# A change to a kernel

A Trainium2 kernel in raw Bass. Each change is traced through the code before it is run; then its result is given, and at the end why.

## The inputs

From the reference program:

~~~python
D_MODEL = 2048
BATCH = 1
SEQ = 512
DEPTH = 2
N_EVEN = (DEPTH + 1) // 2
N_ODD = DEPTH // 2
RMS_EPS = 1e-6
DA_HEADS = 8
DA_QK_DIM = 64
DA_V_DIM = 2 * DA_QK_DIM
DA_WIDTH = DA_HEADS * DA_V_DIM
DA_QK_WIDTH = DA_HEADS * 2 * DA_QK_DIM
DA_QBLOCK = 128
GD_HEADS = 8
GD_DK = 128
GD_DV = 128
GD_WIDTH = GD_HEADS * GD_DV
GD_QKV = 2 * GD_HEADS * GD_DK + GD_WIDTH
GD_CONV = 4
GD_CHUNK = 64
EVEN_MIX = DA_WIDTH + GD_WIDTH
EV_A_END = 2 * DA_QK_WIDTH + 2 * DA_WIDTH
EV_SPLITS = (DA_QK_WIDTH, 2 * DA_QK_WIDTH, 2 * DA_QK_WIDTH + DA_WIDTH, EV_A_END, EV_A_END + GD_QKV, EV_A_END + GD_QKV + GD_WIDTH, EV_A_END + GD_QKV + GD_WIDTH + GD_HEADS)
EVEN_IN = EV_A_END + GD_QKV + GD_WIDTH + 2 * GD_HEADS
SW_HEADS = 32
SW_KV_HEADS = 4
SW_GROUP = SW_HEADS // SW_KV_HEADS
SW_HEAD_DIM = 64
SW_WIDTH = SW_HEADS * SW_HEAD_DIM
SW_KV_WIDTH = SW_KV_HEADS * SW_HEAD_DIM
SW_WINDOW = 128
ODD_SPLITS = (SW_WIDTH, SW_WIDTH + SW_KV_WIDTH, SW_WIDTH + 2 * SW_KV_WIDTH)
def setup_inputs(seed: int = 0) -> dict:
    key = jax.random.key(seed)
    ks = jax.random.split(key, 21)
    f32 = jnp.float32
    d = D_MODEL
    def nrm(k, shape, s):
        return jax.random.normal(k, shape, f32) * s
    dt = jnp.exp(jax.random.uniform(ks[14], (N_EVEN, GD_HEADS), f32, math.log(1e-3), math.log(1e-1)))
    return {
        'x': nrm(ks[0], (BATCH, SEQ, d), 1.0),
        'c': nrm(ks[1], (BATCH, d), 1.0),
        'norm_w': 1.0 + nrm(ks[2], (DEPTH, d), 0.02),
        'ada_w': nrm(ks[3], (DEPTH, d, 3 * d), 0.5 * d ** -0.5),
        'ada_b': nrm(ks[4], (DEPTH, 3 * d), 0.02),
        'ev_w_in': nrm(ks[5], (N_EVEN, d, EVEN_IN), d ** -0.5),
        'ev_w_out': nrm(ks[6], (N_EVEN, EVEN_MIX, d), EVEN_MIX ** -0.5),
        'ev_lam_q1': nrm(ks[7], (N_EVEN, DA_QK_DIM), 0.1),
        'ev_lam_k1': nrm(ks[8], (N_EVEN, DA_QK_DIM), 0.1),
        'ev_lam_q2': nrm(ks[9], (N_EVEN, DA_QK_DIM), 0.1),
        'ev_lam_k2': nrm(ks[10], (N_EVEN, DA_QK_DIM), 0.1),
        'ev_diff_norm': 1.0 + nrm(ks[11], (N_EVEN, DA_V_DIM), 0.02),
        'ev_conv_w': nrm(ks[12], (N_EVEN, GD_CONV, GD_QKV), GD_CONV ** -0.5),
        'ev_A_log': jnp.log(jax.random.uniform(ks[13], (N_EVEN, GD_HEADS), f32, 1.0, 16.0)),
        'ev_dt_bias': dt + jnp.log(-jnp.expm1(-dt)),
        'ev_delta_norm': 1.0 + nrm(ks[15], (N_EVEN, GD_DV), 0.02),
        'od_w_in': nrm(ks[16], (N_ODD, d, ODD_IN), d ** -0.5),
        'od_w_out': nrm(ks[17], (N_ODD, SW_WIDTH, d), SW_WIDTH ** -0.5),
        'od_sinks': nrm(ks[18], (N_ODD, SW_HEADS), 0.5),
        'final_norm_w': 1.0 + nrm(ks[19], (d,), 0.02),
    }
def setup_inputs(seed=0):
    import zlib
    import numpy as np
    out = dict(_drawn_inputs(seed))
    spreads = {}
    factors = {'norm_w': 8.0,
     'ada_b': 3.316,
     'ev_lam_q1': 64.0,
     'ev_lam_k1': 64.0,
     'ev_lam_q2': 8.0,
     'ev_lam_k2': 8.0,
     'ev_diff_norm': 8.0,
     'ev_A_log': 3.03,
     'ev_delta_norm': 8.0,
     'od_sinks': 64.0,
     'final_norm_w': 8.382}
    for name, (base, spread) in spreads.items():
        noise = np.random.default_rng([zlib.crc32(name.encode()), seed]).standard_normal(out[name].shape)
        drawn = base * np.exp(spread * noise) if base else spread * noise
        out[name] = jnp.asarray(drawn.astype(out[name].dtype))
    for name, factor in factors.items():
        out[name] = (out[name] * factor).astype(out[name].dtype)
    return out
~~~

## The kernel

This version passes the check below. Parts that the changes do not touch are left out, as marked.

~~~python
from contextlib import ExitStack
import numpy as np
import concourse.bass as bass
from concourse import mybir
F32 = mybir.dt.float32
F32R = mybir.dt.float32r
ALU = mybir.AluOpType
ACT = mybir.ActivationFunctionType
AX = mybir.AxisListType.X
P = 128
D = 2048
T = 512
# ... lines 13 to 21 left out
N_EARLY = 5
# ... lines 23 to 28 left out
CONST_PARTS = [("ident", 128), ("ones", 128), ("tri", 128), ("lev", 5 * 32), ("neg", 128),
               ("id32", 32), ("quad", 2), ("dist0", 512), ("slope0", 8), ("slope1", 32), ("sel", 2), ("part", 64), ("spread", 128), ("nbias", 2)]
# ... lines 31 to 41 left out
def constants():
# ... lines 43 to 45 left out
    c["ones"] = np.ones((P, P))
# ... lines 47 to 61 left out
    c["spread"] = np.broadcast_to(p[:, None] % 32 == 0, (P, P))
# ... lines 63 to 72 left out
def build(nc, t, debug=None):
    ctx = ExitStack()
    with ctx:
        def sb(name, shape, dt=F32, where=ctx):
            return where.enter_context(nc.sbuf_tensor(name, shape, dt))
        def sem(name):
            return ctx.enter_context(nc.semaphore(name))
        mov_hi = sb("mov_hi", [P, KC * T], F32R)
        mov_lo = sb("mov_lo", [P, KC * T], F32R)
        res = sb("res", [P, KC * T])
# ... lines 83 to 86 left out
        ADA_W = 512
        ada_t = sb("ada_t", [P, 4 * ADA_W])
        ada_acc = sb("ada_acc", [P, ADA_W])
# ... lines 90 to 93 left out
        silu_c = sb("silu_c", [P, KC])
# ... lines 95 to 105 left out
        def con(name, rows=slice(0, P)):
            a, w = CONST_AT[name]
            return const[rows, a:a + w]
        ident = con("ident")
        ones = con("ones")
        ph = ExitStack()
        x_in = [sb(f"x_in{i}", [P, 4 * ADA_W], where=ph) for i in range(2)]
# ... lines 113 to 116 left out
        ada_row = sb("ada_row", [P, ADA_W], where=ph)
        ada_x = sb("ada_x", [P, 4 * ADA_W], where=ph)
        ada_q = [ada_t[:], x_in[0][:], x_in[1][:], ada_x[:]]
# ... lines 120 to 141 left out
        S = sb("S", [P, P], where=l0)
# ... lines 143 to 190 left out
        SA0, SA1, TR, OA, GO, GW = bank[2:8]
# ... lines 192 to 194 left out
        w_pack, w_early, ada_first, ada_late = t["w_pack"], t["w_early"], t["ada_first"], t["ada_late"]
        in_par = sem("in_par")
        in_const = sem("in_const")
        in_x = [sem(f"in_x{q}") for q in range(4)]
        tanh_c = sem("tanh_c")
        silu_c_ok = sem("silu_c_ok")
# ... lines 201 to 206 left out
        hn_ok = sem("hn_ok")
        hi_ok = sem("hi_ok")
        lo_ok = sem("lo_ok")
        modA_ok = sem("modA_ok")
        in_ada_p = [sem(f"in_ada_p{i}") for i in range(4)]
# ... lines 212 to 217 stand in the diff
        ada_col_out = sem("ada_col_out")
        in_ada = [sem(f"in_ada{i}") for i in range(2)]
        ada_used = sem("ada_used")
        ada_sum = sem("ada_sum")
        ada_out = sem("ada_out")
# ... lines 223 to 226 left out
        v_step = sem("v_step")
# ... lines 228 to 329 left out
        def wait(eng, s, v):
            if v > 0:
                eng.wait_ge(s, v)
# ... lines 333 to 355 left out
        lev = lambda l: con("lev")[:, 32 * l:32 * l + 32].unsqueeze(1).to_broadcast([P, 4, 32])
# ... lines 357 to 363 left out
        def silu_n(h, k):
            early = h < N_EARLY
            return N_EARLY + 5 * h - min(h, N_EARLY) + {"before": 0, "k": 1, "q": 2, "z3": 2 if early else 3, "v": 3 if early else 4,
                                                        "z7": 4 if early else 5}[k]
# ... lines 368 to 387 left out
        SC1 = ((SA0, SA1), (GW, OA))
# ... lines 389 to 399 left out
        def _(sp):
            sp.dma_start(params[:], t["params"]).then_inc(in_par, 16)
            sp.dma_start(const[:], t["consts0"]).then_inc(in_par, 16)
            sp.dma_start(res[:, 0:4 * T], t["x_t"][0]).then_inc(in_x[0], 16)
            def load_w(it, m, n0):
                if it * m + n0 < 2:
                    sp.wait_ge(wle_ok, 7 + n0)
                wait(sp, w_lo_ok, it * (4 * m) + 4 * (n0 - 1))
# ... lines 408 to 435 stand in the diff
            def head_loads(h):
                for c in range(NC0):
                    if (h, c) in AT0 and not (c == 0 and h == 0):
                        load_w(0, 0, AT0[h, c] + 1)
                    ada_pair(8 * h + c)
                    if c == 3 and h == 0:
                        sp.wait_ge(grow_ok, 1)
                        sp.dma_start(g_spill[:, :], kd[0:NH0, :]).then_inc(g_spilled, 16)
                        sp.wait_ge(g_spilled, 16)
                    if c == 5 and h < NH0 - 1:
                        sp.wait_ge(qg_ok, h + 1)
                        sp.dma_start(gB[:], g_spill[h + 1:h + 2, :].to_broadcast([P, T])).then_inc(in_g, 16)
            for h in range(NH0):
                head_loads(h)
            def out_loads(i, n0, nxt, xr_, base, last, ahead=0):
                for c in range(2):
                    wait(sp, res_ok, i * 2 + (base + c - 1))
                    n = 2 * i + c
                    sp.dma_start(xr_[c][:, 0:T], x_spill[n] if base else t["x_t"][n // 4, :, n % 4 * T:n % 4 * T + T])\
# ... lines 455 to 460 left out
            def out_stores(i):
                for c in range(2):
                    sp.wait_ge(res_ok, i * 2 + (c + 1))
                    sp.dma_start(x_spill[bass.ds(i * 2 + c, 1), :, :].rearrange("a p t -> (a p) t"),
                                 res[:, bass.ds(i * (2 * T) + c * T, T)]).then_inc(spilled, 16)
# ... lines 466 to 469 left out
            sp.wait_ge(dy_ok, NH0)
# ... lines 471 to 480 left out
            sp.dma_start(dist1[:], t["consts1"]).then_inc(in_kv, 16)
            load_w(0, 0, N_L1)
            for c in range(2):
                sp.wait_ge(kvf_ok, c + 1)
                sp.dma_start(k_spill[c * P:(c + 1) * P, :], kv_f[:]).then_inc(k_out, 16)
                sp.wait_ge(k_out, 16 * (c + 1))
            sp.wait_ge(k_out, 32)
            def group_loads(g):
                for c in range(1, 9):
                    if c == 2:
                        wait(sp, s1_ok, g * GH)
                        for r in range(2):
                            sp.dma_start(kcur[R[r], P:P + T],
# ... lines 494 to 499 left out
            sp.wait_ge(spilled, 16 * 16)
            load_w(0, 2, N_OUT1 + 1)
            load_w(0, 2, N_OUT1 + 2)
            sp.wait_ge(y1_ok, 4 * NG1)
# ... lines 504 to 507 left out
            def store(p, a, b):
                t0, t1 = PARTS[p]
                sp.dma_start(t["out"][:, KC * t0 + a * (t1 - t0):KC * t0 + b * (t1 - t0)], out_part(p, a, b)).then_inc(stored, 16)
            for p in range(2):
                for n, (a, b) in enumerate(OUT_D):
                    sp.wait_ge(fo_ok, p * (KC - N_POOL) + b - N_POOL)
                    store(p, a, b)
                    sp.wait_ge(po_ok, p * N_POOL + OUT_P[n][1])
                    store(p, *OUT_P[n])
            sp.wait_ge(stored, 2 * 16 * (len(OUT_D) + len(OUT_P)))
        @block.tensor
        def _(pe):
            mm = nc.tensor.matmul
            def proj_slot(n0, m, it, s, free=None, first=None, order=range(KC), done=None):
# ... lines 522 to 526 left out
                elif order is LATE:
                    pe.wait_ge(w_lo_ok, 4 * n0 + max(order[2 * s], order[2 * s + 1]) // 4 + 1)
                elif s % 2 == 0:
# ... lines 530 to 535 left out
                    mm(PJ[r], w_hi[r][:, ks], mov_hi[:, kt], start=(j == 0), stop=False)
                    mm(PJ[r], w_hi[r][:, ks], mov_lo[:, kt], start=False, stop=False)
                    ins = mm(PJ[r], w_lo[r][:, ks], mov_hi[:, kt], start=False, stop=(j == KC - 1))
                if s == SLOTS - 1:
                    ins.then_inc(proj, 1)
                if done is not None:
# ... lines 542 to 558 stand in the diff
                if part == 0:
                    pe.wait_ge(wle_ok, e + 1)
                if part % 2 == 0:
                    pe.wait_ge(lo_ok, k + 1)
                kt = slice(k * T, k * T + T)
                for b in range(part % 2 * 3, part % 2 * 3 + 3):
                    ks = slice((kk * NB_E + b) * P, (kk * NB_E + b) * P + P)
                    mm(EARLY[b], w_hi[e % 2][:, ks], mov_hi[:, kt], start=(k == 0), stop=False)
                    mm(EARLY[b], w_hi[e % 2][:, ks], mov_lo[:, kt], start=False, stop=False)
                    ins = mm(EARLY[b], w_lo[e % 2][:, ks], mov_hi[:, kt], start=False, stop=(k == KC - 1))
                    if k == KC - 1 or (part == 3 and b == NB_E - 1):
                        ins.then_inc(proj_e, 1)
            pe.wait_ge(in_par, 32)
            pe.wait_ge(zero_ok, 1)
            mm(GW, ada_row[:, 0:P], ada_row[:], start=True, stop=True)
            pe.wait_ge(silu_c_ok, 1)
            for e in range(8):
                if e == 1:
                    pe.wait_ge(sqx_ok, KC - 1)
                    mm(OA, ones, sqx[:], start=True, stop=True).then_inc(ss_k, 1)
# ... lines 579 to 590 stand in the diff
                early(7, part)
            def gates_turn():
                pe.wait_ge(ba_sb, 1)
                pe.wait_ge(silu_ok, 4)
                for i in range(TT):
                    ins = nc.tensor.transpose(TR[:, i * P:i * P + P], ba_f[:, i * P:i * P + P], ident)
                ins.then_inc(ba_up, 1)
            def gates_sums():
                pe.wait_ge(gates_ok, 1)
                g_all = gate_g[:].rearrange("p t h -> p (t h)")
                for j, m in enumerate((con("tri"), sums[:, 0:P], sums[:, P:2 * P], ones, sums[:, 2 * P:3 * P])):
                    mm(OA[:, 32 * j:32 * j + 32], m, g_all, start=True, stop=True)
                for i in range(TT):
                    ins = mm(TR[0:NH0, i * P:i * P + P], gate_g[:, i, :], con("tri"), start=True, stop=True)
                ins.then_inc(gsum, 1)
            def all_sums(before, h):
# ... lines 607 to 611 left out
                for q, buf in enumerate((tmpK, tmpQ, tA, pa[1])):
                    if (h, before)[q // 2] is not None:
                        ins = mm(SA0[Q[q], :], con("part")[:, 32 * (q // 2):32 * (q // 2) + 32], buf[:], start=True, stop=True,
                                 tile_position=(0, 32 * q))
                ins.then_inc(sums_ok, 1)
            def all_spread(before, h):
# ... lines 618 to 621 left out
                for q, out in enumerate((SA0, SA1, TR, GW)):
                    if (h, before)[q // 2] is not None:
                        ins = mm(out, con("spread", Q[q]), tmpK[Q[q], :], start=True, stop=True, tile_position=(32 * q, 0))
                ins.then_inc(spread_ok, 1)
            def g_rows():
                pe.wait_ge(gB_ok, 1)
                for i in range(TT):
                    ins = mm(GW[:, i * P:i * P + P], gB[:, i * P:i * P + P], con("tri"), start=True, stop=True)
# ... lines 630 to 637 left out
            def k_tokens(h):
                wait(pe, grn_ok, h)
# ... lines 640 to 648 left out
            def blocks(out_ap, lhs, rhs):
                for i in range(TT):
                    for q in range(4):
                        c = slice(32 * i, 32 * i + 32)
                        ins = mm(out_ap[Q[q], c], lhs(q, i, c), rhs(q, i, c), start=True, stop=True, tile_position=(32 * q, 32 * q))
# ... lines 654 to 656 left out
            def inverse_first(h):
                settle()
                pe.wait_ge(xt0_ok, h + 1)
                blocks(SA0[:, P:2 * P], lambda q, i, c: XX[Q[q], 1, c], lambda q, i, c: con("id32", Q[q])).then_inc(x1_ok, 1)
# ... lines 661 to 671 left out
            def last_y(h):
                settle()
                pe.wait_ge(xlast_ok, h + 1)
                for i in range(TT):
                    for q in (0, 2):
                        c = slice(32 * i, 32 * i + 32)
                        ins = mm(SA0[Q[q + 1], c], MT[Q[q], i, 32:64], XX[Q[q], 0, c], start=True, stop=True,
                                 tile_position=(32 * q, 32 * q + 32))
                ins.then_inc(y_ok, 1)
            def last_z(h):
                settle()
                pe.wait_ge(yev_ok[5], h + 1)
                for i in range(TT):
                    c = slice(32 * i, 32 * i + 32)
                    for q in (0, 2):
                        mm(SA1[Q[q], P + 32 * i:P + 32 * i + 32], Y[Q[q + 1], c], XX[Q[q + 1], 1, c], start=True, stop=True,
                           tile_position=(32 * q + 32, 32 * q))
                for i in range(TT):
                    c = slice(32 * i, 32 * i + 32)
                    ins = mm(SA1[Q[1], c], XX[Q[1], 1, c], Y[Q[1], c], start=True, stop=True, tile_position=(32, 32))
# ... lines 692 to 719 left out
            def scan_a(h, c):
                pe.wait_ge(S_ok, h * 3 + c)
                mm(GW[:, 0:P], WT[:, c, :], S[:], start=True, stop=True).then_inc(ws_ok, 1)
            def scan_b(h, c):
                cc = slice(c * P, c * P + P)
                if c == 0:
                    wait(pe, gy_ok, h)
# ... lines 727 to 733 left out
                if c < TT - 1:
                    ins = mm(GW[:, P:2 * P], kd[:, cc], new, start=True, stop=True)
# ... lines 736 to 761 left out
            def values(h):
                pe.wait_ge(ATev_ok, h * 4 + 4)
                pe.wait_ge(ada_out, h + 1)
                for b in range(TT):
                    for j in range(b + 1):
                        a = (b * (b + 1) // 2 + j) * P
                        ins = mm(OA[:, b * P:b * P + P], vtok[:, j, :], AT[:, a:a + P], start=(j == 0), stop=(j == b))
                ins.then_inc(pv_ok, 1)
            def ada_stage(b, out):
                pe.wait_ge(ada_used, 16 * (b + 1))
                wait(pe, ada_out, b)
                for j in range(4):
                    for q in range(4):
                        ins = mm(out[Q[q], j:j + 1], ada_acc[:, j * P + 32 * q:j * P + 32 * q + 32], ones[:, 0:1], start=True, stop=True,
                                 tile_position=(0, 32 * q))
                ins.then_inc(ada_sum, 1)
            def head_ada(h):
# ... lines 779 to 782 left out
                ada_stage(h, OA)
# ... lines 784 to 838 left out
            def row_sums(stage, osq_):
                pe.wait_ge(acc_ok, (KC - 2) * (stage + 1))
                mm(TR, ones, (sqa0, sqa1)[stage][:], start=True, stop=False)
                if stage == 0:
                    ada_stage(B_OUT0 + 3, OA)
                pe.wait_ge(osq_ok, KC * (stage + 1))
                mm(TR, ones, osq_[1][:], start=False, stop=True).then_inc(oss_ok, 1)
            def out_chunks(i, n0, base, first, last, osq_):
                for c in range(2):
# ... lines 848 to 853 left out
                    if n % 4 == 3 and n < KC - 1:
                        ada_stage(B_OUT0 + n // 4, OA)
# ... lines 856 to 877 left out
            def scores1(g, w):
# ... lines 879 to 882 left out
                wait(pe, t1_ok, 16 * g + 4 * w)
                wait(pe, ev1_ok, g * GH + 2 * w)
                for n in range(4):
                    for half_ in range(2):
                        q0, k0 = n * P + 64 * half_, n % 2 * 256 + 64 * half_
                        for r in range(2):
                            ins = mm(SC1[n // 2][r][R[half_], k0:k0 + 192], q1[R[r], w * T + q0:w * T + q0 + 64],
                                     kcur[R[r], q0:q0 + 192], start=True, stop=True, tile_position=(64 * r, 64 * half_))
                    if n % 2 == 1:
                        ins.then_inc(s1_ok, 1)
            def turn1(g, u):
                pe.wait_ge(r1_ok, g * GH + u + 1)
                wait(pe, ev1_ok, g * GH + u - 1)
                if u == 6:
                    pe.wait_ge(ada_out, B_L1 + g + 1)
                for n in range(4):
                    ins = nc.tensor.transpose((TR, OA)[u % 2][:, n * P:n * P + P], pr[u % 2][:, n * P:n * P + P], ident)
# ... lines 900 to 969 left out
            def part_sum(p, c):
                t0, t1 = PARTS[p]
                if c == 0:
                    pe.wait_ge(acc_ok, 2 * KC - 5)
                    mm((TR, OA)[p][:, t0:t1], ones, sqa1[:, t0:t1], start=True, stop=False)
                pe.wait_ge(sq_part, 2 * p + c + 1)
                ins = mm((TR, OA)[p][:, t0:t1], ones, osq2[c][:, t0:t1], start=False, stop=(c == 1))
# ... lines 977 to 993 left out
        def _(act):
            f = nc.scalar.activation
            step = Chain(act, a_step)
            def split_hi(n0, m, it, q):
                r = w_ring(n0)
                if q == 0:
# ... lines 1000 to 1002 left out
                    wait(act, proj, it * m + (n0 - 1))
                c = slice(q * 4 * P, q * 4 * P + 4 * P)
                f(w_hi[r][:, c], w_raw[r][:, c], ACT.Copy).then_inc(w_hi_ok, 1)
            act.wait_ge(in_par, 32)
            f(silu_c[:], cols[:, 0:KC], ACT.Tanh, scale=0.5).then_inc(tanh_c, 1)
            nc.scalar.preload_act_table_set("natural_log_exp_and_others")
            for k in range(KC):
                if k >= 3:
                    act.wait_ge(sqx_ok, k - 2)
                if k % 4 == 0:
                    act.wait_ge(in_x[k // 4], 16)
                f(sq[k % 2][:] if k > 0 else sqx[:], res[:, k * T:k * T + T], ACT.Square).then_inc(sq_ok, 1)
# ... lines 1015 to 1017 left out
            def affine(k, A, B, buf):
                act.wait_ge(hn_ok, k + 1)
                step(f(buf, buf, ACT.Identity, scale=A, bias=B))
                f(mov_hi[:, k * T:k * T + T], buf, ACT.Copy).then_inc(hi_ok, 1)
            act.wait_ge(ss_k, 1)
            rstd(rstd0[:], OA, 1.0 / D).then_inc(rstd_ok, 1)
            act.wait_ge(gsteps, 1)
            f(small[:, 8:10], small[:, 8:10], ACT.Exp)
            f(small[:, 16:24], alog, ACT.Exp).then_inc(gsteps_a, 1)
            def early_hi(e):
# ... lines 1028 to 1039 stand in the diff
                    affine(k, modA[:, k:k + 1], mod[:, k:k + 1], (hh + sq)[k % 4][:])
            for q in range(4):
                split_hi(0, 0, 0, q)
            act.wait_ge(proj_e, 8)
            f(ba_f[:], PJ[0], ACT.Copy).then_inc(ba_sb, 1)
            act.wait_ge(lo_ok, KC)
# ... lines 1046 to 1053 left out
            def gates_b():
                act.wait_ge(gsteps, 3)
                for j, dst in ((1, c_kg), (2, c_kd)):
                    f(dst[:].rearrange("p t h -> p (t h)"), OA[:, 32 * j:32 * j + 32], ACT.Exp)
                f(egl[:].rearrange("p t h -> p (t h)"), OA[:, 96:128], ACT.Exp).then_inc(gsteps_a, 1)
            def to_raw(h, i):
# ... lines 1060 to 1063 left out
                f(raw[:, 3:3 + T], PJ[w_ring(n0)], ACT.Copy).then_inc(raw_in, 1)
# ... lines 1065 to 1077 left out
            def aqk_out(h, i):
                n0 = AT0[h, 4 + i]
                act.wait_ge(proj, n0 + 1)
                f((aq, ak)[i][:], PJ[w_ring(n0)], ACT.Copy, scale=(0.125, 1.0)[i]).then_inc(aqk_ok, 1)
            def decays(h):
                act.wait_ge(dT_ok, h + 1)
                f(pa[0][:], pa[0][:], ACT.Exp).then_inc(dec_ok, 1)
                for i in range(TT):
                    rows = (GW if h == 0 else gB)[:, i * P:i * P + P]
                    ins = f(gB[:, i * P:i * P + P], rows, ACT.Exp, bias=first_sum[:, i, h:h + 1])
                ins.then_inc(egc_ok, 1)
            def v_copy(h):
                act.wait_ge(vtr_ok, h + 1)
                f(cv[:], TR, ACT.Copy).then_inc(vt_ok, 1)
            def y_copy(h, l):
                act.wait_ge(y_ok, h * 5 + l)
                if l < 5:
                    f(Y, SA0[:, 0:P], ACT.Copy).then_inc(yev_ok[l], 1)
                else:
                    f(Y[Q[1], :], SA0[Q[1], 0:P], ACT.Copy)
                    f(Y[Q[3], :], SA0[Q[3], 0:P], ACT.Copy).then_inc(yev_ok[l], 1)
            def across_copy(h):
                act.wait_ge(off_ok[0], h + 1)
                f(YA[R[1], :], SA0[R[1], 0:256], ACT.Copy).then_inc(off_ok[1], 1)
            def w_copy(h):
                act.wait_ge(W_ok, h + 1)
                f(WT[:], tile4(SA1), ACT.Copy).then_inc(wt_ok, 1)
            def vtok_copy(h):
                act.wait_ge(avt_ok, h + 1)
                f(vtok[:], tile4(TR), ACT.Copy).then_inc(vtok_ok, 1)
# ... lines 1108 to 1114 left out
            def turn_copy(h, b):
                act.wait_ge(at_ok, h * 4 + b + 1)
                a = b * (b + 1) // 2 * P
                f(AT[:, a:a + (b + 1) * P], TR[:, 0:(b + 1) * P], ACT.Copy).then_inc(ATev_ok, 1)
# ... lines 1119 to 1121 left out
            def att_square(h):
                act.wait_ge(pv_ok, h + 1)
                f(pa[1][:], OA, ACT.Square).then_inc(dsq_ok, 1)
            def all_rstd(before, h):
# ... lines 1126 to 1130 left out
                f(tmpK[rows, :], tmpK[rows, :], ACT.Exp, scale=-0.5, bias=con("nbias", rows)[:, 1:2]).then_inc(rn_ok, 1)
            def spread_copies(before, idx):
                act.wait_ge(spread_ok, idx + 1)
                f(pa[1][:], GW, ACT.Copy).then_inc(drn_ok, 1)
                f(tA[:], TR, ACT.Copy).then_inc(grn_ok, 1)
# ... lines 1136 to 1156 left out
            def split_y(j):
                k = LATE[j]
                act.wait_ge(gy_ok if k >= NH0 else dy_ok, k % NH0 + 1)
                f(mov_hi[:, k * T:k * T + T], res[:, k * T:k * T + T], ACT.Copy).then_inc(hi_ok, 1)
# ... lines 1161 to 1205 left out
            def out_chunks(i, n0, base, osq_, last_n=False, after=None, split=False):
                for c in range(2):
                    for q in range(4):
                        if split and c == 0:
                            split_hi(n0 + 2, 2, i, q)
                        elif not (last_n and c == 1) and not split:
# ... lines 1212 to 1216 left out
                    f(osq_[c][:] if n > 0 else (sqa0, sqa1)[base // KC][:], res[:, n * T:n * T + T], ACT.Square).then_inc(osq_ok, 1)
# ... lines 1218 to 1231 left out
            for c in range(4):
# ... lines 1233 to 1239 left out
                f(kv_f[:], PJ[w_ring(N_KV + c)], ACT.Copy).then_inc(kvf_ok, 1)
# ... lines 1241 to 1246 left out
            def q1_copy(g, w):
                n0 = N_L1 + 2 * w
                act.wait_ge(proj, g * 8 + (n0 + 1))
                f(q1[:, w * T:w * T + T], PJ[w_ring(n0)], ACT.Copy, scale=0.125).then_inc(q1_ok, 1)
# ... lines 1251 to 1262 left out
            def group(g, before=None):
                st = merged(group_stages(g), group_stages(before) if before is not None else {})
                for s in range(8 * SLOTS):
# ... lines 1266 to 1275 left out
                    elif s % 2 == 0:
# ... lines 1277 to 1280 left out
            def split_y1(ks):
                for k in ks:
                    act.wait_ge(y1_ok, k + 1)
                    f(mov_hi[:, k * T:k * T + T], res[:, k * T:k * T + T], ACT.Copy).then_inc(hi_ok, 1)
# ... lines 1285 to 1291 left out
            def final_scale(i, c):
                n = 2 * i + c
                if n < N_POOL:
                    act.wait_ge(osq_ok, KC + n + 1)
                    f(res[:, n * T:n * T + T], res[:, n * T:n * T + T], ACT.Copy,
# ... lines 1297 to 1303 left out
            for p, (t0, t1) in enumerate(PARTS):
                for c in range(2):
# ... lines 1306 to 1309 left out
                    f(osq2[c][:, t0:t1], res[:, k * T + t0:k * T + t1], ACT.Square).then_inc(sq_part, 1)
                act.wait_ge(oss_ok, p + 2)
                step(f(rs2[0][:, t0:t1], (TR, OA)[p][:, t0:t1], ACT.Ln, scale=1.0 / D, bias=EPS))
# ... lines 1313 to 1315 left out
        def _(dve):
# ... lines 1317 to 1324 left out
            V.memset(ada_row[:], 0.0).then_inc(zero_ok, 1)
            dve.wait_ge(in_par, 32)
            dve.wait_ge(tanh_c, 1)
            step(V.scalar_tensor_tensor(out=silu_c[:], in0=silu_c[:], scalar=1.0, in1=cols[:, 0:KC],
                                        op0=ALU.add, op1=ALU.mult))
            V.tensor_scalar(silu_c[:], silu_c[:], 0.5, None, ALU.mult).then_inc(silu_c_ok, 1)
            def ada_tile(kk):
                w, c = ada_t[:, kk % 4 * ADA_W:(kk % 4 + 1) * ADA_W], silu_c[:, kk:kk + 1]
                if kk == 0:
                    ins = V.tensor_scalar(ada_acc[:], w, c, None, ALU.mult)
                else:
                    ins = V.scalar_tensor_tensor(out=ada_acc[:], in0=w, scalar=c, in1=ada_acc[:], op0=ALU.mult, op1=ALU.add)
                ins.then_inc(ada_used, 1)
            def ada_next(b, kk):
                dve.wait_ge(in_ada[kk // 2 % 2], 64 * b + 16 * (kk // 4 + 1))
                if kk > 0:
                    dve.wait_ge(ada_used, 16 * b + kk)
                else:
                    wait(dve, ada_sum, b)
                ada_tile(kk)
            def ada_finish(b, out):
                dve.wait_ge(ada_sum, b + 1)
                c = slice(ADA_AT[b], ADA_AT[b] + 4)
                V.tensor_tensor(mod[:, c], out[:, 0:4], ada_b[:, c], ALU.add).then_inc(ada_out, 1)
            def norm0(k):
                if k >= 4:
                    dve.wait_ge(lo_ok, k - 3)
                V.tensor_tensor((hh + sq)[k % 4][:], res[:, k * T:k * T + T], rstd0[:], ALU.mult).then_inc(hn_ok, 1)
# ... lines 1353 to 1356 left out
            def norm1(k):
                if k >= 4:
                    dve.wait_ge(lo_ok, 2 * KC + k - 3)
                V.scalar_tensor_tensor(out=(h1 + osq)[k % 4][:], in0=res[:, k * T:k * T + T], scalar=modA[:, KC + k:KC + k + 1],
                                       in1=rstd1[:], op0=ALU.mult, op1=ALU.mult).then_inc(hn_ok, 1)
            def split_lo1(k):
# ... lines 1363 to 1368 stand in the diff
                    dve.wait_ge(sqx_ok, k - 1)
                V.tensor_tensor(sqx[:], sqx[:], sq[k % 2][:], ALU.add).then_inc(sqx_ok, 1)
            dve.wait_ge(in_const, 32)
            lv = lamv[:].rearrange("p (a b c) -> p a b c", a=2, b=2)
            step(V.tensor_tensor(lamp[:].rearrange("p (a c) -> p a c", a=2), lv[:, :, 0, :], lv[:, :, 1, :], ALU.mult))
            V.tensor_reduce(small[:, 8:10], lamp[:].rearrange("p (a c) -> p a c", a=2), AX, ALU.add).then_inc(gsteps, 1)
# ... lines 1375 to 1378 left out
            def early_lo(e):
                dve.wait_ge(whe_ok, e + 1)
                V.tensor_tensor(w_lo[e % 2][:, 0:EW], w_raw[e % 2][:, 0:EW], w_hi[e % 2][:, 0:EW].bitcast(F32), ALU.subtract)\
                    .then_inc(wle_ok, 1)
            def lam_steps():
                dve.wait_ge(gsteps_a, 1)
                step(V.tensor_tensor(sm(LAM), sm(8), sm(9), ALU.subtract))
                step(V.tensor_scalar(sm(LAM), sm(LAM), LAM_INIT, None, ALU.add))
# ... lines 1387 to 1393 left out
                step(V.tensor_copy(sm(NBIAS), con("nbias")[:, 0:1]))
                step(V.tensor_copy(small[Q[3], NBIAS:NBIAS + 1], small[Q[3], LEPS:LEPS + 1]))
            sm = lambda c: small[:, c:c + 1]
            dve.wait_ge(rstd_ok, 1)
            for e in range(8):
# ... lines 1399 to 1404 stand in the diff
                dve.wait_ge(ada_col_out, e + 1)
# ... lines 1406 to 1412 stand in the diff
                    lam_steps()
            for q in range(4):
                split_lo(0, 0, 0, q)
            for h, (buf, bank_) in enumerate(zip(hh + sq + [sqx], (PJ[1], SA0, SA1, TR, GO))):
                dve.wait_ge(tanh_ok, h + 1)
                V.scalar_tensor_tensor(out=res[:, (NH0 + h) * T:(NH0 + h) * T + T], in0=buf[:], scalar=1.0, in1=bank_,
                                       op0=ALU.add, op1=ALU.mult).then_inc(silu_ok, 1)
            step(V.memset(raw[:, 0:3], 0.0))
            def gates_a():
# ... lines 1422 to 1425 left out
                step(V.tensor_tensor(a, a, heads(dtb), ALU.add))
# ... lines 1427 to 1429 left out
            def gates_b():
                dve.wait_ge(gsteps_a, 2)
                dve.wait_ge(gsteps, 2)
                step(V.tensor_scalar(beta[:], g_tmp[0][:], 0.5, 0.5, ALU.mult, ALU.add))
                step(V.tensor_tensor(gate_g[:], g_tmp[1][:], g_tmp[3][:], ALU.add))
                step(V.tensor_tensor(gate_g[:], gate_g[:], small[:, 16:24].unsqueeze(1).to_broadcast([P, 4, 8]), ALU.mult))
                V.tensor_scalar(gate_g[:], gate_g[:], -1.0, None, ALU.mult).then_inc(gates_ok, 1)
            def gates_c():
                dve.wait_ge(gsum, 1)
                flat = lambda ap: ap[:].rearrange("p t h -> p (t h)")
                V.tensor_copy(flat(gc), OA[:, 0:32])
                V.tensor_copy(kd[0:NH0, :], TR[0:NH0, :]).then_inc(grow_ok, 1)
                V.tensor_copy(flat(first_sum), OA[:, 128:160]).then_inc(gsteps, 1)
# ... lines 1443 to 1448 left out
            def split_y(j):
                k = LATE[j]
                dve.wait_ge(hi_ok, KC + j + 1)
                V.tensor_tensor(mov_lo[:, k * T:k * T + T], res[:, k * T:k * T + T],
                                mov_hi[:, k * T:k * T + T].bitcast(F32), ALU.subtract).then_inc(lo_ok, 1)
            def conv(h, i, taps=range(4)):
# ... lines 1455 to 1458 left out
                for j in taps:
# ... lines 1460 to 1462 left out
                    else:
                        ins = V.scalar_tensor_tensor(out=dst[:], in0=raw[:, j:j + T], scalar=tap, in1=dst[:],
                                                     op0=ALU.mult, op1=ALU.add)
# ... lines 1466 to 1469 left out
            def conv_silu(h, i):
                dst, u = (ck, cq, cv)[i], (tmpK, tmpQ, tmpK)[i]
                dve.wait_ge(tanh_ok, silu_n(h, "kqv"[i]))
                V.scalar_tensor_tensor(out=dst[:], in0=u[:], scalar=1.0, in1=dst[:], op0=ALU.add, op1=ALU.mult)\
                    .then_inc(silu_ok, 1)
            def z_silu(h, c):
                dve.wait_ge(tanh_ok, silu_n(h, ("z3", "z7")[c // 4]))
                off = (NH0 if c == 3 else 0) * T
                V.scalar_tensor_tensor(out=res[:, bass.ds(h * T + off, T)], in0=cq[:], scalar=1.0, in1=PJ[w_ring(AT0[h, c])],
                                       op0=ALU.add, op1=ALU.mult).then_inc(silu_ok, 1)
# ... lines 1480 to 1485 left out
            def decay_exponents(h):
# ... lines 1487 to 1491 left out
                step(V.tensor_tensor(dec, tile4(GW if h == 0 else gB[:]), head_col(gc, h).to_broadcast([P, 4, P]), ALU.subtract))
                V.tensor_tensor(dec, dec, con("neg").unsqueeze(1).to_broadcast([P, 4, P]), ALU.add).then_inc(dT_ok, 1)
# ... lines 1494 to 1498 left out
            def kk_decay(h):
                dve.wait_ge(kk_ok, h + 1)
                dve.wait_ge(dec_ok, h + 1)
                wait(dve, pv_ok, h)
# ... lines 1503 to 1507 left out
                step(V.tensor_scalar(MD, MT[:, :, 32:64], con("quad")[:, 1:2], None, ALU.mult))
                V.scalar_tensor_tensor(out=MD, in0=MT[:, :, 0:32], scalar=con("quad")[:, 0:1], in1=MD,
                                       op0=ALU.mult, op1=ALU.add).then_inc(kk_out, 1)
# ... lines 1511 to 1523 left out
            def inverse_start(h):
                dve.wait_ge(kk_out, 2 * h + 2)
                step(V.tensor_tensor(CT, MD, lev(0), ALU.mult))
                V.tensor_tensor(tile4(XT_), CT, con("id32").unsqueeze(1).to_broadcast([P, 4, 32]), ALU.add)\
# ... lines 1528 to 1560 left out
            def new_values(h, c):
                dve.wait_ge(ws_ok, h * 3 + c)
                V.scalar_tensor_tensor(out=vnew[:], in0=GW[:, 0:P], scalar=nbeta[:, c, h:h + 1],
                                       in1=bU[:, c * P:c * P + P], op0=ALU.mult, op1=ALU.add).then_inc(vn_ok, 1)
            def new_state(h, c):
                dve.wait_ge(so_ok, h * 4 + c + 1)
                if c == 0:
                    V.tensor_copy(S[:], GW[:, P:2 * P]).then_inc(S_ok, 1)
                    return
                V.scalar_tensor_tensor(out=S[:], in0=S[:], scalar=egl[:, c, h:h + 1],
                                       in1=GW[:, P:2 * P], op0=ALU.mult, op1=ALU.add).then_inc(S_ok, 1)
            def gated(h, out_bank, buf, w, off, ready, done):
                dve.wait_ge(ready, h + 1)
                step(V.scalar_tensor_tensor(out=buf[:], in0=out_bank, scalar=sm(w), in1=buf[:], op0=ALU.mult, op1=ALU.mult))
                y = res[:, bass.ds(h * T + off * T, T)]
                V.tensor_tensor(y, y, buf[:], ALU.mult).then_inc(done, 1)
            def biased(h, b):
                E = P * (b + 1)
                pb, s_ = plane(h, b)
                for m, src in ((0, SA0), (1, SA1)):
# ... lines 1581 to 1583 left out
                    V.scalar_tensor_tensor(out=pb[m][:, 0:E], in0=con("dist0")[:, T - E:T],
                                           scalar=con("slope0")[:, bass.ds(h, 1)], in1=src[:, 0:E],
# ... lines 1586 to 1589 left out
            def combine(h, b):
# ... lines 1591 to 1596 left out
                V.scalar_tensor_tensor(out=pb[0][:, 0:E], in0=pb[1][:, 0:E], scalar=s_[:, 7:8], in1=pb[0][:, 0:E],
                                       op0=ALU.mult, op1=ALU.add).then_inc(da_a, 1)
            def tail_stages(h):
# ... lines 1600 to 1610 left out
                st.setdefault(29, []).append(lambda: gated(h, OA, pa[1], WSUB, 0, drn_ok, dy_ok))
# ... lines 1612 to 1629 left out
            def head(h, before=None):
# ... lines 1631 to 1652 left out
                ada_finish(h, OA)
# ... lines 1654 to 1671 left out
            def add_square(n, base, osq_):
# ... lines 1673 to 1677 left out
                V.tensor_tensor(acc[:], acc[:], osq_[n % 2][:], ALU.add).then_inc(acc_ok, 1)
            def out_chunks(i, n0, base, xr_, xbase, gate, osq_, last_n=False, after=None, split=False):
                for c in range(2):
# ... lines 1681 to 1693 left out
                    V.scalar_tensor_tensor(out=res[:, bass.ds(i * (2 * T) + c * T, T)], in0=PJ[w_ring(n0 + c)],
                                           scalar=mod[:, bass.ds(i * 2 + (gate + c), 1)], in1=xr_[c][:, 0:T],
                                           op0=ALU.mult, op1=ALU.add).then_inc(res_ok, 1)
# ... lines 1697 to 1728 left out
            def z1_silu(g, c):
                dve.wait_ge(th1_ok, g * 4 + c + 1)
                V.scalar_tensor_tensor(out=res[:, bass.ds(g * (4 * T) + c * T, T)], in0=u1[:], scalar=1.0,
                                       in1=PJ[w_ring(N_L1 + 2 * c + 1)], op0=ALU.add, op1=ALU.mult).then_inc(z1_ok, 1)
            blk = lambda ap: ap.rearrange("p (n c) -> p n c", n=4)
            def biased1(g, w, hf):
# ... lines 1735 to 1741 left out
                if hf == 0:
                    wait(dve, tr1_ok, GH * g + 2 * w)
# ... lines 1744 to 1837 left out
            for p, (t0, t1) in enumerate(PARTS):
                for c in range(2):
# ... lines 1840 to 1842 left out
                    V.scalar_tensor_tensor(out=res[:, k * T + t0:k * T + t1], in0=PJ[w_ring(N_OUT1 + k)][:, t0:t1],
                                           scalar=mod[:, 80 + k:80 + k + 1], in1=xr2[c][:, t0:t1],
                                           op0=ALU.mult, op1=ALU.add).then_inc(res_part, 1)
# ... lines 1846 to 1901 left out
~~~

## The check

Each version is built for the chip and then run in the instruction-level simulator with its race detector on. The run must end, and the outputs must be finite and agree with the reference within bounds. A version can fail by a data race, a semaphore race, a deadlock, NaN or inf, wrong values, a read of memory that it has not written, or a refusal by the build. The simulator fills memory that was never written with NaN and refuses most reads of bytes that still belong to an earlier tile.

## Change 1, to the kernel above

~~~diff
--- before.py
+++ after.py
@@ -212,6 +212,7 @@
         whe_ok = sem("whe_ok")
         wle_ok = sem("wle_ok")
         proj_e = sem("proj_e")
+        ade_used = sem("ade_used")
         ada_p_used = sem("ada_p_used")
         ada_row_ok = sem("ada_row_ok")
         ada_col = sem("ada_col")
@@ -408,28 +409,34 @@
                 sp.dma_start(w_raw[w_ring(n0)][:], w_pack[bass.ds(it * m + n0, 1), :, :].rearrange("a p c -> (a p) c"))\
                     .then_inc(in_w[w_ring(n0)], 16)
             def first_ada(e, q):
-                u = 4 * e + q
-                wait(sp, ada_p_used, u - 3)
-                sp.dma_start(ada_q[u % 4], ada_first[u]).then_inc(in_ada_p[u % 4], 16)
+                if q == 0:
+                    wait(sp, ade_used, e)
+                elif e > 0:
+                    sp.wait_ge(ada_p_used, 3 * (e - 1) + q)
+                sp.dma_start(ada_q[q], ada_first[4 * e + q]).then_inc(in_ada_p[q], 16)
             def early_w(e):
                 wait(sp, wle_ok, e - 1)
                 sp.dma_start(w_raw[e % 2][:, 0:EW], w_early[e]).then_inc(in_w[e % 2], 16)
-            for q in range(4):
-                first_ada(0, q)
-                if q < 3:
-                    sp.dma_start(res[:, (q + 1) * 4 * T:(q + 2) * 4 * T], t["x_t"][q + 1]).then_inc(in_x[q + 1], 16)
-                if q == 0:
+            first_ada(0, 0)
+            for q in range(1, 4):
+                sp.dma_start(res[:, q * 4 * T:(q + 1) * 4 * T], t["x_t"][q]).then_inc(in_x[q], 16)
+                if q == 1:
                     sp.dma_start(lamv[:], t["lam"]).then_inc(in_const, 16)
                     sp.dma_start(sums[:], t["consts2"]).then_inc(in_const, 16)
+                first_ada(0, q)
             early_w(0)
+            first_ada(1, 0)
             for e in range(1, 8):
-                for q in range(4):
-                    first_ada(e, q)
-                    if q == 0:
-                        early_w(e)
+                early_w(e)
+                first_ada(e, 1)
+                if e < 7:
+                    first_ada(e + 1, 0)
+                first_ada(e, 2)
+                first_ada(e, 3)
             load_w(0, 0, 0)
             load_w(0, 0, 1)
-            sp.wait_ge(ada_p_used, 32)
+            sp.wait_ge(ada_p_used, 24)
+            sp.wait_ge(ade_used, 8)
             def ada_pair(n):
                 wait(sp, ada_used, 2 * n - 2)
                 sp.dma_start(ada_t[:, n % 2 * 2 * ADA_W:(n % 2 + 1) * 2 * ADA_W], ada_late[n]).then_inc(in_ada[n % 2], 16)
@@ -542,17 +549,16 @@
                     ins.then_inc(done, 1)
             EARLY = [PJ[0], PJ[1], SA0, SA1, TR, GO]
             def ada_products(e, q):
-                u = 4 * e + q
-                pe.wait_ge(in_ada_p[u % 4], 16 * (u // 4 + 1))
+                pe.wait_ge(in_ada_p[q], 16 * (e + 1))
                 for j in range(4):
                     kk = 4 * q + j
-                    ins = mm(GW[32 * j:32 * j + 1, :], silu_c[:, kk:kk + 1], ada_q[u % 4][:, j * ADA_W:(j + 1) * ADA_W],
-                             start=(q == 0), stop=(q == 3), tile_position=(0, 32 * j))
+                    ins = mm(GW[32 * j:32 * j + 1, :], silu_c[:, kk:kk + 1], ada_q[q][:, j * ADA_W:(j + 1) * ADA_W],
+                             start=(q == 1), stop=(q == 3), tile_position=(0, 32 * j))
                 ins.then_inc(ada_p_used, 1)
             def ada_columns(e):
                 pe.wait_ge(ada_row_ok, e + 1)
                 for j in range(4):
-                    ins = mm(OA[:, 4 * e + j:4 * e + j + 1], ada_row[:, j * P:j * P + P], con("spread")[:, 0:1], start=True, stop=True)
+                    ins = mm(OA[:, 4 * e + j:4 * e + j + 1], (ada_acc, ada_row)[e % 2][:, j * P:j * P + P], ones[:, 0:1], start=True, stop=True)
                 ins.then_inc(ada_col, 1)
             def early(e, part):
                 kk, k = part // 2, 2 * e + part // 2
@@ -579,12 +585,16 @@
                     pe.wait_ge(rstd_ok, 1)
                 if e > 0:
                     ada_columns(e - 1)
-                for q in range(4):
-                    ada_products(e, q)
-                    if q == 0 and e >= 2:
-                        early(e - 2, 3)
-                    elif q > 0 and e >= 1:
-                        early(e - 1, q - 1)
+                ada_products(e, 1)
+                ada_products(e, 2)
+                if e >= 2:
+                    early(e - 2, 3)
+                if e >= 1:
+                    early(e - 1, 0)
+                ada_products(e, 3)
+                if e >= 1:
+                    early(e - 1, 1)
+                    early(e - 1, 2)
             ada_columns(7)
             early(6, 3)
             for part in range(4):
@@ -1028,12 +1038,7 @@
                 act.wait_ge(in_w[e % 2], 16 * (e // 2 + 1))
                 wait(act, proj_e, e - 1)
                 f(w_hi[e % 2][:, 0:EW], w_raw[e % 2][:, 0:EW], ACT.Copy).then_inc(whe_ok, 1)
-            def early_row(e):
-                act.wait_ge(ada_p_used, 4 * (e + 1))
-                wait(act, ada_col, e)
-                f(ada_row[:], GW, ACT.Copy).then_inc(ada_row_ok, 1)
             for e in range(8):
-                early_row(e)
                 early_hi(e)
                 act.wait_ge(modA_ok, e + 1)
                 for k in (2 * e, 2 * e + 1):
@@ -1363,6 +1368,20 @@
                 dve.wait_ge(hi_ok, 2 * KC + k + 1)
                 V.scalar_tensor_tensor(out=mov_lo[:, k * T:k * T + T], in0=(h1 + osq)[k % 4][:], scalar=mod[:, 48 + k:48 + k + 1],
                                        in1=mov_hi[:, k * T:k * T + T].bitcast(F32), op0=ALU.add, op1=ALU.subtract).then_inc(lo_ok, 1)
+            ada_acc_of = lambda e: (ada_acc, ada_row)[e % 2][:]
+            def early_ada(e):
+                dve.wait_ge(in_ada_p[0], 16 * (e + 1))
+                for j in range(4):
+                    w, c = ada_q[0][:, j * ADA_W:(j + 1) * ADA_W], silu_c[:, j:j + 1]
+                    if j == 0:
+                        step(V.tensor_scalar(ada_acc_of(e), w, c, None, ALU.mult))
+                    else:
+                        ins = V.scalar_tensor_tensor(out=ada_acc_of(e), in0=w, scalar=c, in1=ada_acc_of(e), op0=ALU.mult, op1=ALU.add)
+                        if j < 3:
+                            step(ins)
+                        else:
+                            ins.then_inc(ade_used, 1)
+            early_ada(0)
             for k in range(1, KC):
                 dve.wait_ge(sq_ok, k + 1)
                 if k >= 2:
@@ -1399,6 +1418,11 @@
                 k2 = slice(2 * e, 2 * e + 2)
                 norm0(2 * e)
                 norm0(2 * e + 1)
+                early_lo(e)
+                if e < 7:
+                    early_ada(e + 1)
+                dve.wait_ge(ada_p_used, 3 * (e + 1))
+                V.tensor_tensor(ada_acc_of(e), GW, ada_acc_of(e), ALU.add).then_inc(ada_row_ok, 1)
                 dve.wait_ge(ada_col, e + 1)
                 V.tensor_tensor(halves(mod[:, 0:2 * KC])[:, :, k2], OA[:, 4 * e:4 * e + 4].rearrange("p (c k) -> p c k", c=2),
                                 halves(ada_b[:, 0:2 * KC])[:, :, k2], ALU.add).then_inc(ada_col_out, 1)
@@ -1406,7 +1430,6 @@
                 V.scalar_tensor_tensor(out=modA[:, k2], in0=mod[:, KC + 2 * e:KC + 2 * e + 2], scalar=1.0,
                                        in1=cols[:, C_NORM + 2 * e:C_NORM + 2 * e + 2],
                                        op0=ALU.add, op1=ALU.mult).then_inc(modA_ok, 1)
-                early_lo(e)
                 split_lo0(2 * e)
                 split_lo0(2 * e + 1)
                 if e == 1:
~~~

### Trace

1. The diff, hunk by hunk.
- New semaphore `ade_used`.
- SP: `first_ada` refills slot 0 (`ada_t`) on `ade_used` and slots 1 to 3 (`x_in[0]`, `x_in[1]`, `ada_x`) on `ada_p_used`. Loads are reordered, with closing waits of 24 and 8.
- PE: products run for q = 1..3 into GW, with start at q == 1. Columns read `ada_acc` or `ada_row` against `ones[:, 0:1]` into OA. The turns are reordered.
- ACT: `early_row` is gone.
- DVE: `early_ada` accumulates slot 0 times `silu_c[:, 0..3]` into `ada_acc` or `ada_row`, called before the square loop for e = 0. In the e loop, `early_lo` moves up, then come `early_ada(e + 1)` and a GW add that increments `ada_row_ok`.

2. Arithmetic. GW is zeroed on all partitions by `mm(GW, ada_row[:, 0:P], ada_row[:], start=True...)`, and the products then write rows 0, 32, 64 and 96. The DVE add yields GW plus the per-partition part for kk = 0..3. Contracting 128 partitions with ones sums the four rows, the zero rows and the DVE part, which is the full 16-term sum. Shapes agree: `ada_acc` and `ada_row` are [128, 512], and each column block is 128 wide. The add has one PSUM input and one SBUF input, which is legal on VectorE.

3. Slot reuse on SP. For e = 1, q = 2, the wait is `ada_p_used` >= 2; PE's order is q = 1, 2, 3, so count 2 is products(0, 2), the reader of that slot. For e = 4, q = 3 the wait is 12, which is products(3, 3). For e = 7, q = 1 it is 19, products(6, 1). Slot 0 at e waits `ade_used` >= e, so `early_ada(e - 1)` has read it. Each counter therefore matches its own reader, and the DMA semaphores have one DMA in flight per slot.

4. GW and OA banks. DVE's add waits `ada_p_used` 3(e + 1): 3, 15 at e = 4, 24 at e = 7. PE's next products come after `ada_columns(e)`, behind `pe.wait_ge(ada_row_ok, e + 1)`, so GW is not written during the read. The OA columns for e are written after the add of e, which DVE issues after `dve.wait_ge(ada_col_out, e)` from the turn before. Both banks have an ordering chain.

5. Can the moved waits form a cycle? DVE turn 0 needs in_ada_p[0] = 32, from `first_ada(1, 0)`, which waits `ade_used` 1, met before the loop. In turn 4, `early_ada(5)` needs SP's turn 4: `early_w(4)` waits `wle_ok` 3 and `first_ada(4, 1)` waits 10, both from earlier turns; `first_ada(5, 0)` waits `ade_used` 5, issued in DVE turn 3. ACT's `early_hi(4)` needs `proj_e` 3, from `early(2, 3)` in PE turn 4, whose inputs are products(4, 1) and (4, 2) and `ada_columns(3)`, all fed from turn 3 or SP's turn 4. At e = 7 no slot 0 load is left to wait for. No cycle appears.

6. Does the add read an accumulator whose last write is unordered? `early_ada(e)` ends with `ins.then_inc(ade_used, 1)` and no DVE wait on it. For e < 7, `early_ada(e + 1)` waits in_ada_p[0], whose DMA waited for `ade_used` e + 1, so the write is complete. For e = 7, the add of turn 6 follows `early_ada(7)` on DVE; its `ada_row_ok` leads to `ada_col` 7, which DVE awaits. This relies on in-order completion on DVE, as with `f(small[:, 8:10], ...Exp)`, covered by the following instruction's `gsteps_a`. It holds.

7. `ada_row` for odd e: PE's zero matmul reads it first. `early_ada(1)` is after `dve.wait_ge(rstd_ok, 1)`, which derives from `ss_k` on a later PE matmul; TensorE matmuls complete in program order. Later rewrites (`early_ada(e + 2)`) come after `ada_col` e + 1. Closed by `dve.wait_ge(ada_col, e + 1)`.

8. Who writes `silu_c` before the first `early_ada`? DVE itself does: `V.tensor_scalar(silu_c[:], silu_c[:], 0.5, None, ALU.mult).then_inc(silu_c_ok, 1)`. That instruction is not wrapped in `step`, and only PE waits for `silu_c_ok`. The preceding write of `silu_c` is wrapped, showing that this kernel orders a DVE read after a DVE write by a wait.

9. What lies between that write and the first read? The printed lines are function definitions, then `early_ada(0)`. Its only leading wait is `dve.wait_ge(in_ada_p[0], 16)`. That DMA, `first_ada(0, 0)`, has `wait(sp, ade_used, 0)`, which emits nothing, so its completion says nothing about DVE. The first instruction is `step(V.tensor_scalar(ada_acc_of(e), w, c, None, ALU.mult))` with `c = silu_c[:, 0:1]`. `step` receives an instruction already emitted, so its wait can only follow it. Lines 1353 to 1356 are left out, between the printed function definitions.

10. Is engine order enough for that read? The Trainium skill's VectorE page says that without a semaphore between two consecutive DVE instructions a `[P,1]` statistic used as the next one's per-partition scalar operand is read stale, and that the DRAIN does not make this safe. This is the same pattern: the unhalved `silu_c` column may be read. For j = 1..3 the chain wait after j = 0 covers the write, so the exposed read is j = 0 of e = 0 alone.

11. Tail: `ada_pair` rewrites `ada_t` after `ade_used` >= 8, and `ada_p_used` >= 24 covers the other slots. `ada_next(0, 0)` rewrites `ada_acc` after `ada_col` 8. No further fault there.

12. Weighing. The missing wait is met on every schedule, near the start, and no printed line orders the `silu_c` write with the scalar read. Nothing else fails. The race detector should report a DVE write-then-read on `silu_c` in `early_ada(0)`.

Verdict before the run: it fails with a data race (chance of passing: 6 in 100).

### Result

The version failed with a data race.

~~~text
RaceCondition: Single-core race (core 0)
READ(silu_c) without proper synchronization with prior op WRITE(silu_c) which is DVE instruction #3, but this READ is only synchronized with DVE instructions through #2.
Prior Instruction I-14558 : DVE TensorScalarPtr wait:S[v_step]>=1 out=[dt.float32@silu_c_set:[[16, 128], [1, 16]]] in=[dt.float32@silu_c_set:[[16, 128], [1, 16]], 0.5] op0=AluOpType.mult reverse0=False op1=AluOpType.bypass reverse1=False apply_transpose=False is_tensor_scalar_addr=False is_scalar_tensor_tensor=False is_tensor_tensor_scan=False negate_second_output=False  update:S[silu_c_ok]++1
Current Instruction I-14560 : DVE TensorScalarPtr wait:S[in_ada_p0]>=16 out=[dt.float32@ada_acc_set:[[512, 128], [1, 512]]] in=[dt.float32@ada_t_set:[[2048, 128], [1, 512]], dt.float32@silu_c_set:[[16, 128], [1, 1]]] op0=AluOpType.mult reverse0=False op1=AluOpType.bypass reverse1=False apply_transpose=False is_tensor_scalar_addr=False is_scalar_tensor_tensor=False is_tensor_tensor_scan=False negate_second_output=False  update:S[v_step]++1
~~~

## Trying a fix

Steps 8 to 10 found it: prior instruction #3, I-14558, is the halving that raises `silu_c_ok`; the reader, I-14560, takes `silu_c` as scalar in `early_ada(0)`, waits only for `in_ada_p0` at 16 and is synchronized through #2. DVE needs a wait on `silu_c_ok` there.

~~~diff
--- before.py
+++ after.py
@@ -1382,4 +1382,5 @@
                         else:
                             ins.then_inc(ade_used, 1)
+            dve.wait_ge(silu_c_ok, 1)
             early_ada(0)
             for k in range(1, KC):
~~~

The halving raises `silu_c_ok` on completion and stands earlier on DVE, so the wait is met and adds no cycle. The semaphore has one printed increment, and PE's wait for it stays valid. All later reads of `silu_c` follow this wait. The risk is a second fault hidden so far, such as the GW add of turn 7 reading what `early_ada(7)` wrote; that is ordered through `ada_col` 7, and the other counts match. Chance of passing: 88 in 100.

The patched version passed the check.

The pass confirms that a wait on `silu_c_ok` before `early_ada(0)` closes the only fault the check meets; the patched version was not run on a chip. The patch cures the fault and gives up no part of the change. "All later reads of `silu_c` follow this wait" holds for DVE only: PE's products rest on their own `pe.wait_ge(silu_c_ok, 1)`. The printed code shows no other place to mend.

## Why change 1 failed

The deciding rule is the message's, and the Trainium skill's VectorE page agrees: engine order and the DRAIN do not make a `[P,1]` scalar operand safe on the same engine. Before the change, PE's `pe.wait_ge(silu_c_ok, 1)` protected the products, and DVE used these columns as scalars only in the much later `ada_tile`. A chip could read the unhalved column; the DMA wait may often hide this by delay, but does not order it.

The trace in hindsight. The verdict before the run was right, and steps 8 to 10 decided it. The recounted waits hold: 2, 12 and 19 for slots 1 to 3, 3, 15 and 24 for the adds, and 10 and 5 in step 5.

Step 6 rests for e = 7 on in-order completion on DVE, argued by a ScalarE analogy. The first run stopped at the earlier race and left that open; the patched version runs the same add with no added wait, and the race detector accepts it. Steps 8 and 9 inferred how `step` waits, since `Chain` is left out; the message's `v_step` fields agree.

To carry over. When a change makes an engine read a buffer that the same engine wrote earlier, check that an explicit drain stands between the two or that a wait before the read can be met only once the write is complete, above all for a per-partition scalar operand on VectorE. The writer's own semaphore serves, and so does one whose increment is ordered after the write's completion, as `ada_col` 7 is for the add of turn 7; a wait on an unrelated DMA does not.
